# A change to a kernel

A Trainium2 kernel in raw Bass. Each change is traced through the code before it is run; then its result is given, and at the end why.

## The inputs

From the reference program:

~~~python
D_MODEL = 1024
BATCH = 1
SEQ = 512
DEPTH = 1
DEC_BATCH = 8
DEC_SEQ = 16
PAST_LEN = 1024
CHUNK = 64
GM_CHUNK = 128
GM_HEADS = 8
GM_HEAD_DIM = 128
GM_WIDTH = GM_HEADS * GM_HEAD_DIM
SSD_HEADS = 16
SSD_HEAD_DIM = 64
SSD_WIDTH = SSD_HEADS * SSD_HEAD_DIM
SSD_GROUPS = 2
SSD_STATE = 128
CONV_W = 4
CONV_DIM = SSD_WIDTH + 2 * SSD_GROUPS * SSD_STATE
D_MIX = GM_WIDTH + SSD_WIDTH
D_IN_PROJ = 2 * GM_WIDTH + SSD_WIDTH + CONV_DIM + SSD_HEADS
D_FF = 2816
N_MOD = 9
EPS = 1e-6
kernel_name = "hymba_gmlp_ssd_macaron_adaln_stream"
_drawn_inputs = setup_inputs
def setup_inputs(seed: int = 0) -> dict:
    key = jax.random.key(seed)
    ks = jax.random.split(key, 25)
    f32 = jnp.float32
    def nrm(k, shape, s):
        return jax.random.normal(k, shape, f32) * s
    dt0 = jnp.exp(jax.random.uniform(ks[17], (DEPTH, SSD_HEADS), f32, math.log(1e-3), math.log(1e-1)))
    return {
        "x_prompt": nrm(ks[0], (BATCH, SEQ, D_MODEL), 1.0),
        "x_sample": nrm(ks[1], (DEC_BATCH, DEC_SEQ, D_MODEL), 1.0),
        "state_ssm": nrm(ks[2], (DEPTH, DEC_BATCH, SSD_HEADS, SSD_HEAD_DIM, SSD_STATE), 0.1),
        "state_conv": nrm(ks[3], (DEPTH, DEC_BATCH, CONV_W - 1, CONV_DIM), 0.5),
        "c_prompt": nrm(ks[4], (BATCH, D_MODEL), 1.0),
        "c_sample": nrm(ks[5], (DEC_BATCH, D_MODEL), 1.0),
        "w_ada": nrm(ks[6], (DEPTH, D_MODEL, N_MOD * D_MODEL), 0.5 * D_MODEL ** -0.5),
        "b_ada": nrm(ks[7], (DEPTH, N_MOD * D_MODEL), 0.02),
        "norm_g": 1.0 + nrm(ks[8], (DEPTH, 3, D_MODEL), 0.02),
        "ffn_w1": nrm(ks[9], (DEPTH, 2, D_MODEL, 2 * D_FF), D_MODEL ** -0.5),
        "ffn_w2": nrm(ks[10], (DEPTH, 2, D_FF, D_MODEL), D_FF ** -0.5),
        "w_in": nrm(ks[11], (DEPTH, D_MODEL, D_IN_PROJ), D_MODEL ** -0.5),
        "gm_norm_g": 1.0 + nrm(ks[12], (DEPTH, GM_WIDTH), 0.02),
        "gm_ws": nrm(ks[13], (DEPTH, GM_HEADS, GM_CHUNK, GM_CHUNK), GM_CHUNK ** -0.5),
        "gm_b": 1.0 + nrm(ks[14], (DEPTH, GM_HEADS, GM_CHUNK), 0.02),
        "conv_w": nrm(ks[15], (DEPTH, CONV_W, CONV_DIM), CONV_W ** -0.5),
        "conv_b": nrm(ks[16], (DEPTH, CONV_DIM), 0.02),
        "dt_bias": dt0 + jnp.log(-jnp.expm1(-dt0)),
        "a_log": jnp.log(jax.random.uniform(ks[18], (DEPTH, SSD_HEADS), f32, 1.0, 16.0)),
        "d_skip": 1.0 + nrm(ks[19], (DEPTH, SSD_HEADS), 0.1),
        "ssd_norm_g": 1.0 + nrm(ks[20], (DEPTH, SSD_WIDTH), 0.02),
        "w_out": nrm(ks[21], (DEPTH, D_MIX, D_MODEL), D_MIX ** -0.5),
        "final_norm_g": 1.0 + nrm(ks[22], (D_MODEL,), 0.02),
        "w_ada_final": nrm(ks[23], (D_MODEL, 2 * D_MODEL), 0.5 * D_MODEL ** -0.5),
        "b_ada_final": nrm(ks[24], (2 * D_MODEL,), 0.02),
    }
def setup_inputs(seed=0):
    import zlib
    import numpy as np
    out = dict(_drawn_inputs(seed))
    spreads = {}
    factors = {'gm_norm_g': 8.398,
     'gm_b': 46.035,
     'd_skip': 5.295,
     'ssd_norm_g': 32.939,
     'final_norm_g': 2.875,
     'b_ada_final': 2.833}
    for name, (base, spread) in spreads.items():
        noise = np.random.default_rng([zlib.crc32(name.encode()), seed]).standard_normal(out[name].shape)
        drawn = base * np.exp(spread * noise) if base else spread * noise
        out[name] = __import__('jax').numpy.asarray(drawn.astype(out[name].dtype))
    for name, factor in factors.items():
        out[name] = (out[name] * factor).astype(out[name].dtype)
    return out
~~~

## The kernel

This version passes the check below. Parts that the changes do not touch are left out, as marked.

~~~python
from contextlib import ExitStack
import concourse.bass as bass
from concourse import mybir
F32 = mybir.dt.float32
F32R = mybir.dt.float32r
ACT = mybir.ActivationFunctionType
ALU = mybir.AluOpType
AX = mybir.AxisListType
P = 128
D_MODEL = 1024
SEQ = 512
DEC_BATCH = 8
DEC_SEQ = 16
TOK = SEQ + DEC_BATCH * DEC_SEQ
HALF = TOK // 2
BANK = 512
TT = TOK // P
ST = TT - 1
KD = D_MODEL // P
NSTR = 1 + DEC_BATCH
GRP = TOK // DEC_SEQ
D_FF = 2816
FF_TILES = D_FF // P
PARTS = (4, 4, 4, 4, 3, 3)
PART0 = (0, 4, 8, 12, 16, 19)
PLAIN = 2
KQ = KD // 2
WB = KQ * P
SLOTS = 7
# ... lines 30 to 44 left out
MODT = (N_MOD + 2) * KD
# ... lines 46 to 60 left out
PAIR = 2 * DEC_SEQ
ADA_COLS = 2 * P
ADA_FIRST = 2 * D_MODEL // ADA_COLS
# ... lines 64 to 66 left out
FIRST_ROWS = {0: (1,), 1: (2, 3), 2: (4,), 3: (5,), 4: (6,), 5: (7,)}
FIRST_COLS = {0: (0, 1), 1: (2, 3), 3: (4, 5), 5: (6, 7)}
ADA_MAIN = N_MOD * D_MODEL // ADA_COLS
ADA_ALL = (N_MOD + 2) * D_MODEL // ADA_COLS
DUOS = (ADA_ALL - ADA_FIRST) // 2
DUO_GAP = (12, 14)
def trunk_program(nc, x_prompt, x_sample, state_ssm, state_conv, c_prompt, c_sample, w_ada, b_ada, norm_g,
# ... lines 74 to 83 left out
    xT = sb("xT", [P, KD * TOK])
    hn_hi = sb("hn_hi", [P, KD * TOK], F32R)
    hn_lo = sb("hn_lo", [P, KD * TOK], F32R)
# ... lines 87 to 93 left out
    modc = sb("modc", [P, MODT, NSTR])
    gate = sb("gate", [P, 3, KD * GRP])
    par = sb("par", [P, N_PAR])
    ident = sb("ident", [P, P])
    ones_mean = sb("ones_mean", [P, 1])
    ones = sb("ones", [P, P])
    upto = sb("upto", [P, 2, P])
    after = sb("after", [P, 2, P])
    after_r = sb("after_r", [P, 2, P], F32R)
    stream_of = sb("stream_of", [P, DEC_BATCH])
    rT = sb("rT", [P, TOK])
    ssum = sb("ssum", [P, TOK])
    sq = sb("sq", [P, TOK])
    tmp = [sb(f"tmp{i}", [P, TOK]) for i in range(2)]
    tms = [sb(f"tms{i}", [P, P]) for i in range(2)]
    xadd = sb("xadd", [P, TOK])
    eps_t = sb("eps_t", [P, 1])
    rcol = sb("rcol", [P, TT])
# ... lines 112 to 127 left out
    hid_hi = sb("hid_hi", [P, KQ * TOK], F32R, reg)
    hid_lo = sb("hid_lo", [P, KQ * TOK], F32R, reg)
# ... lines 130 to 197 left out
    y_row = sb("y_row", [P, TT, D_MODEL], stack=reg)
    reg.close()
    acc = [ps("acc0", 2 * BANK), ps("acc1", 2 * BANK)]
    pB = ps("pB", 2 * BANK)
    pC = ps("pC", 2 * BANK)
# ... lines 203 to 218 left out
    d_mm, d_row, d_tr, d_sum = sem("d_mm"), sem("d_row"), sem("d_tr"), sem("d_sum")
    ch_mm, ch_row, ch_tr, ch_sum = (
        sem("ch_mm"), sem("ch_row"), sem("ch_tr"), sem("ch_sum"))
    mod_ready = sem("mod_ready")
# ... lines 223 to 227 left out
    blk_hi, blk_lo, blk_done, s_sum = sem("blk_hi"), sem("blk_lo"), sem("blk_done"), sem("s_sum")
    snap, c_sum, silu_done, hidp_done, down_used = (
# ... lines 230 to 232 left out
    x_ready = sem("x_ready")
    hhi_ready, hid_ready = sem("hhi_ready"), sem("hid_ready")
    sq_ready, sq_added = sem("sq_ready"), sem("sq_added")
    rms_mm, rms_sqrt, rcol_ready, r_tr, rinv_ready = (
        sem("rms_mm"), sem("rms_sqrt"), sem("rcol_ready"), sem("r_tr"), sem("rinv_ready"))
    rs_ready, ssum_zero = sem("rs_ready"), sem("ssum_zero")
    half_done, xhalf_ready, sqhalf_ready = sem("half_done"), sem("xhalf_ready"), sem("sqhalf_ready")
    prod_ready, tms_ready = sem("prod_ready"), sem("tms_ready")
# ... lines 241 to 272 left out
    z_tr, z_rowed, row_done, y_out = sem("z_tr"), sem("z_rowed"), sem("row_done"), sem("y_out")
# ... lines 274 to 277 left out
    def tile(t, f):
        return t[:, bass.ds(f * TOK, TOK)]
    def kxn(w, k, n):
        return w[:, 0:k * n].rearrange("p (k n) -> p k n", n=n)
    def mod40(q, f):
        g = gate[:, q, bass.ds(f * GRP, GRP)]
        return g.rearrange("p (h g) -> p h g", h=2).unsqueeze(3).broadcast_to([P, 2, GRP // 2, DEC_SEQ])
# ... lines 285 to 287 left out
        return ap[:, h * HALF:(h + 1) * HALF]
    def wd_of(s, t):
        c, g = divmod(s, SSD_G)
# ... lines 291 to 300 stand in the diff
    def by_stream(ap, n=DEC_SEQ):
        return ap.rearrange("p (b t) -> p b t", t=n)
    ch_rows = [pC[:, i * BANK:i * BANK + ADA_COLS] for i in range(2)]
    q_rows = [pB[:, q * ADA_COLS:(q + 1) * ADA_COLS] for q in range(2)]
    q_cols = [pB[:, BANK + q * 2 * P:BANK + (q + 1) * 2 * P] for q in range(2)]
    ch_cols = [pB[:, i * BANK:i * BANK + 2 * NSTR] for i in range(2)]
    xdt, xds = sq[:, 0:HG * HDIM], xadd[:, 0:HG * HDIM]
# ... lines 308 to 359 left out
    N_PAIR = FF_TILES
    PART_OF = [part for part, kh in enumerate(PARTS) for _ in range(kh)]
    BLK_PAIR, BLK_DOWN, JOB_PAIR, JOB_DOWN, JOB_END = [], [], [], [], []
    for part, kh in enumerate(PARTS):
# ... lines 364 to 370 left out
    NB, JOBS = JOB_END[-1], len(JOB_END)
    SLOT_OF, RAW0 = ((0, 1, 2, 3, 6, 4, 5), (4, 5, 6, 0, 1, 2, 3)), (0, 1)
    FIRST_ROLES = (0, 5, 2, 1, 4, 3, 6)
    BLOCK = {}
# ... lines 375 to 377 left out
    for part, b in enumerate(BLK_DOWN):
# ... lines 379 to 381 left out
    def job_of(b):
        kind, p, j = BLOCK[b]
# ... lines 384 to 395 left out
    def source_of(fi, b):
        kind, p, j = BLOCK[b]
        w = raw[raw_of(fi, job_of(b))]
        if kind == "down":
            c = j % KQ
            return w[:, 0:PARTS[p] * WB].rearrange("p (k n) -> p k n", n=WB)[:, :, c * P:(c + 1) * P]
        if kind == "plain":
            c = (0, 2, 1, 3)[j] if p == 0 else j
            return w[:, c * WB:(c + 1) * WB]
        return (w[:, 0:WB], w[:, 2 * WB:3 * WB], s2w[:, :], w[:, 3 * WB:4 * WB], s1w[:, :], w[:, WB:2 * WB],
                w[:, 0:WB])[j]
    def slot_as(fi, b, lo):
# ... lines 408 to 413 stand in the diff
        return fi * (N_PAIR - PLAIN) + p - PLAIN
    def third_beside(fi, part):
        return fi == 1 and PARTS[part] == KQ - 1
    LOWS_BESIDE = ((0,), (), (), (1,), (2,), (3,), (4,), (5, 6, 7))
    def down_halves(fi, part, d):
        if d == 2 and third_beside(fi, part):
            p = PART0[part] + PARTS[part] - 1
# ... lines 421 to 459 left out
    def after_first(i):
        return not isinstance(i, int) or i > 0
    def evacuated(eng, n, i=0):
# ... lines 463 to 469 stand in the diff
            eng.wait_ge(s, v)
    block = top.enter_context(nc.Block())
    @block.sync
    def _(sp):
        def first_col(col):
            return col if isinstance(col, int) else sp.snap(col)
        def load_unit(n, i, rows, col):
            col = first_col(col)
            wait(sp, wlo_done, n - 1 + i * 2)
            if isinstance(i, int) and n < 2:
                sp.wait_ge(blk_lo, JOB_END[JOBS - 2])
            k = KD
            sp.dma_start(kxn(wraw[n % 2], k, P), rows[:, :, bass.ds(col, P)]).then_inc(w_in_sb[n % 2], 16)
        def load_duo(duo, js=range(2)):
            m = ADA_FIRST + 2 * duo
            src, c = (wada, m) if m < ADA_MAIN else (wadaf, m - ADA_MAIN)
            if duo == DUO_GAP[0] + 1:
                sp.wait_ge(blk_done, BLK_DOWN[-1])
# ... lines 488 to 724 left out
    def _(pe):
        mm = nc.tensor.matmul
        def unit(n, i, hi, lo, k_ready, ks=None):
            p, kt = n % 2, KD
            wh, wl = (kxn(weights(n, i, t, kt * P), kt, P) for t in range(2))
            ks = range(kt) if ks is None else ks
# ... lines 731 to 742 left out
        def unit_by_halves(n, i, hi, lo, k_ready):
            p, kt = n % 2, KD
# ... lines 745 to 747 left out
            for h in range(2):
# ... lines 749 to 754 left out
                if h == 0:
                    last.then_inc(half_done, 1)
# ... lines 757 to 763 left out
        def two_units(n, k_ready):
            for k in range(KD):
# ... lines 766 to 769 left out
                for d in range(2):
                    unit(n + d, 0, hn_hi, hn_lo, lambda k: None, ks=(k,))
        def hn_wait(m):
            return lambda k: pe.wait_ge(hn_ready, m * KD + k + 1)
# ... lines 774 to 788 stand in the diff
                        pe.wait_ge(sqhalf_ready, j + 1)
                    elif c == HALF // P:
                        pe.wait_ge(sq_ready, m * KD)
                    last = mm(out[:, c * P:(c + 1) * P], sq[:, c * P:(c + 1) * P],
                              ones_mean[:, 0:1].broadcast_to([P, P]), start=False, stop=(c >= ST - 1))
            last.then_inc(rms_mm, 1)
        def spread_r(m):
            pe.wait_ge(rcol_ready, m + 1)
            out = pC if m else acc[0]
            for c in (ST, *range(ST)):
                last = nc.tensor.transpose(out[:, c * P:(c + 1) * P], rcol[:, c:c + 1].broadcast_to([P, P]), ident[:, :])
                if c == ST:
                    last.then_inc(r_tr, 1)
            last.then_inc(r_tr, 1)
        def to_tokens(out, src, used, v):
            wait(pe, used, v)
# ... lines 805 to 877 left out
        def plain_first(fi):
            g = fi * NB
            order = [j // 2 + KQ * (j % 2) for j in range(KD)] if fi else FIRST_TILE
            rows, cols = (FIRST_ROWS, FIRST_COLS) if fi == 0 else ({}, {})
# ... lines 882 to 923 left out
        def product(fi, b, out, block, first, groups=None):
# ... lines 925 to 970 left out
        def first_downs(fi, part):
            b, kt, third = fi * NB + BLK_DOWN[part], PARTS[part], third_beside(fi, part)
            other = kt - 1 if kt == KQ - 1 else kt - 2
            pe.wait_ge(hid_ready, fi * N_PAIR + PART0[part] + kt - 1)
            for stretch in range(2):
                for d in range(3 if third else 2):
                    end = other if d else kt - 1
                    ks = range(end, kt) if stretch else range(end)
# ... lines 979 to 981 left out
                    if 0 in ks:
                        pe.wait_ge(blk_lo, b + d + 1)
                        if d == 0:
                            wait(pe, down_used, (fi * len(PARTS) + part) * KD)
                        elif d == 1:
                            pe.wait_ge(c_sum, 3 * (wino_before(fi, PART0[part] + kt - 1) + 1))
                    elif d == 0:
                        pe.wait_ge(hid_ready, fi * N_PAIR + PART0[part] + kt)
# ... lines 990 to 993 left out
                    for k, t, h in left:
                        last = mm(a[h], w[t // 2][:, k, :],
                                  (hid_hi, hid_lo)[t % 2][:, k * TOK + h * HALF:k * TOK + (h + 1) * HALF],
# ... lines 997 to 1020 stand in the diff
            pe.wait_ge(blk_lo, fi * NB + b + 1)
            if d == 1:
                pe.wait_ge(c_sum, 3 * (wino_before(fi, PART0[part] + kt - 1) + 1))
            else:
                wait(pe, down_used, before + max(d - 1 - int(third_beside(fi, part) and d < 5), 0))
            halves_first = part == len(PARTS) - 1 and d == KD - 1
            w = [slot_as(fi, b, lo) for lo in range(2)]
# ... lines 1028 to 1039 stand in the diff
                          (hid_hi, hid_lo)[t % 2][:, k * TOK + h * HALF:k * TOK + (h + 1) * HALF],
                          start=(k == 0 and t == 0), stop=(k == kt - 1 and t == 2))
                if halves_first and h == 0 and k == kt - 1 and t == 2:
                    last.then_inc(half_done, 1)
            last.then_inc(blk_done, 1)
        def ffn(fi):
            cols = None
            for part, kh in enumerate(PARTS):
                for p in range(PART0[part], PART0[part] + kh):
# ... lines 1049 to 1056 left out
                    cols = DUO_ROWS[fi].get(p)
                    if cols is not None:
                        duo_rows(cols)
# ... lines 1060 to 1065 stand in the diff
                    down(fi, part, d)
                    if d == 0:
                        duo_cols(cols)
# ... lines 1069 to 1076 left out
        pe.wait_ge(d_sum, DUO_GAP[0])
# ... lines 1078 to 1299 left out
        for d in range(2):
            unit(U_OG + d, 0, gm_hi, gm_lo, lambda k: pe.wait_ge(gm_ready, KD - 1), ks=range(KD - 1))
# ... lines 1302 to 1313 left out
        def oy(i):
            for d in range(2):
                unit(U_OY + d, i, hn_hi, hn_lo, lambda k: pe.wait_ge(yfm_split, k + 1))
        repeat(pe, None, 0, 0, KD // 2 - 1, oy)
        unit(U_OY + KD - 2, 0, hn_hi, hn_lo, lambda k: None)
        unit_by_halves(U_OY + KD - 1, 0, hn_hi, hn_lo, lambda k: None)
        mean_square(3)
        spread_r(3)
# ... lines 1322 to 1334 stand in the diff
        A = nc.scalar.activation
        def hi(n, i=0):
            if isinstance(i, int) and n + 2 * i >= U_END:
# ... lines 1338 to 1340 left out
            if isinstance(i, int) and n < 2:
                act.wait_ge(blk_done, NB - 3 + n)
            if not isinstance(i, int) or n + 2 * i not in (U_X + 2, U_OG + 2):
                wait(act, unit_done, i * 2 + (n - 1))
            A(weights(n, i, 0, w), wraw[p][:, 0:w], ACT.Copy).then_inc(whi_done, 1)
        def done(n, i=0):
            act.wait_ge(unit_done, i * 2 + (n + 1))
        def blk(fi, b):
            if b >= NB:
                return
            kind, p, j = BLOCK[b]
            if kind == "wino" and j in S_AT:
                act.wait_ge(s_sum, 4 * wino_before(fi, p) + (FIRST_S_AT if p == PLAIN else S_AT)[j])
            elif fi == 0 and kind == "plain" and p == 0:
                act.wait_ge(first_in[j // 2], 32)
# ... lines 1356 to 1362 stand in the diff
        def rms_root(m):
            act.wait_ge(rms_mm, m)
            A(rcol[:, :], pC[:, 0:TOK].rearrange("p (c x) -> p c x", x=P)[:, :, 0], ACT.Sqrt, bias=eps_t[:, 0:1]
              ).then_inc(rms_sqrt, 1)
        def copy_r(m):
            src = pC if m else acc[0]
            act.wait_ge(r_tr, 2 * m + 1)
            A(rT[:, SEQ:TOK], src[:, SEQ:TOK], ACT.Copy).then_inc(rs_ready, 1)
            act.wait_ge(r_tr, 2 * m + 2)
# ... lines 1372 to 1385 stand in the diff
            act.wait_ge(x_ready, ready)
            A(half_of(sq, 1), half_of(tile(xT, KD - 1), 1), ACT.Square).then_inc(sq_ready, 1)
        def norm(m, hn0, shift):
            for f in range(KD):
                b = modc[:, shift + f, 0:1]
                act.wait_ge(prod_ready, prod0[0] + f + 1)
                act.wait_ge(tms_ready, tms0[0] + f + 1)
                A(tile(hn_hi, f), tmp[f % 2][:, :], ACT.Identity, bias=b).then_inc(nhi_ready, 1)
# ... lines 1394 to 1396 left out
        def shifted(fi, order, j, shift):
            t, k = hn_f(order[j])[:, 0:SEQ], shift + order[j]
            act.wait_ge(prod_ready, prod0[0] + j + 1)
            if fi == 0:
                act.wait_ge(mod_ready, j // 2 + 1)
            A(t, t, ACT.Identity, bias=modc[:, k, 0:1], scale=modc[:, KD + k, 0:1]).then_inc(hnf_ready, 1)
        def high(fi, order, j):
            act.wait_ge(hnf_ready, fi * KD + j + 1)
            act.wait_ge(tms_ready, tms0[0] + j + 1)
            A(tile(hn_hi, order[j]), hn_f(order[j]), ACT.Copy).then_inc(nhi_ready, 1)
# ... lines 1407 to 1509 left out
        def wino_pair(fi, p):
# ... lines 1511 to 1549 left out
            if p == PLAIN:
                if p in DUO_ROWS[fi]:
                    duo_row(DUO_ROWS[fi][p])
                act.wait_ge(c_sum, 3 * n + 1)
                snapshot("s0", x_bank[(p + 1) % 2], SLOTS + 1)
            else:
                act.wait_ge(c_sum, 3 * (n + 1))
            A(silg[:, 0:HALF], c11, ACT.Silu)
            act.wait_ge(blk_done, fi * NB + b + 7)
            A(silg[:, HALF:TOK], x, ACT.Silu).then_inc(silu_done, 1)
# ... lines 1560 to 1562 left out
        def ffn(fi, squares):
            last_part = len(PARTS) - 1
            for part, kh in enumerate(PARTS):
# ... lines 1566 to 1571 left out
                        duo_row(DUO_ROWS[fi][p])
                if part == last_part and fi == 0:
                    act.wait_ge(setup_in, 16 * (7 + 3))
# ... lines 1575 to 1599 stand in the diff
        blk(0, 4)
        ffn(0, 0)
        rms_root(1)
        copy_r(1)
        act.wait_ge(mod_ready, 5)
# ... lines 1605 to 1609 left out
        A(stT[:, :, :], pB[:, BANK:BANK + CT * 24].rearrange("p (j r) -> p j r", r=24), ACT.Copy).then_inc(st_done, 1)
        done(U_X)
        A(split2(sq[0:2 * QUAD, :]), halves(pC)[0:2 * QUAD], ACT.Copy).then_inc(dt_rowed, 1)
        def softplus():
# ... lines 1614 to 1616 left out
            A(dt_e[:, :], dt_e[:, :], ACT.Ln, bias=1.0).then_inc(dt_e_ready, 1)
# ... lines 1618 to 1687 left out
        def make_bblk(g):
            act.wait_ge(*((seg_done, TT * SSD_G) if g else (st_mm, ST * SSD_G)))
            for b in range(DEC_BATCH):
                last = A(bblk[g][:, b * NSTATE:(b + 1) * NSTATE], btm[:, ST, g * P:(g + 1) * P], ACT.Copy,
                         scale=stream_of[:, b:b + 1])
# ... lines 1693 to 1774 left out
        for f in range(KD):
            act.wait_ge(yp_ready, f + 1)
            A(tile(hn_hi, f), tmp[f % 2][:, :], ACT.Copy).then_inc(yhi_ready, 1)
# ... lines 1778 to 1781 left out
        for f in range(KD):
            if f:
                hi(U_OY + f + 1)
            wait(act, sq_added, ADDED0[3] + f)
# ... lines 1786 to 1790 left out
            act.wait_ge(x_ready, x0[0] + f + 1)
            A(sq[:, :], tile(xT, f), ACT.Square).then_inc(sq_ready, 1)
        x0[0] += KD
        rms_root(3)
        blk(1, 3)
        copy_r(3)
        norm_ffn(6 * KD)
        for q in range(2):
# ... lines 1799 to 1807 stand in the diff
        st = Steps(dve, dve_step)
        def lo(n, i=0):
            if isinstance(i, int) and n + 2 * i >= U_END:
# ... lines 1811 to 1817 left out
        def add_gated(n, i, f, q, count_x):
# ... lines 1819 to 1826 left out
            if count_x:
                ins.then_inc(x_ready, 1)
# ... lines 1829 to 1838 left out
        def add_samples(x):
            return V.tensor_tensor(out=x[:, SEQ:TOK], in0=x[:, SEQ:TOK], in1=xadd[:, SEQ:TOK], op=ALU.add)
        def add_gated_by_halves(m, a, q, finished, used, after_first_half):
            x = tile(xT, KD - 1)
            dve.wait_ge(half_done, LAST_SQUARE[m] + 1)
            gated_prompt(x, a, q, KD - 1, 0, HALF).then_inc(xhalf_ready, 1)
            after_first_half()
            dve.wait_ge(*finished)
            gated_samples(a, q, KD - 1)
            gated_prompt(x, a, q, KD - 1, HALF, SEQ).then_inc(used[0], 1)
            dve.wait_ge(*used)
            add_samples(x).then_inc(x_ready, 1)
# ... lines 1851 to 1875 left out
        def blk(fi, b):
            if b >= NB:
                return
            kind, p, j = BLOCK[b]
            w = raw[raw_of(fi, job_of(b))]
            if kind == "wino":
                n = wino_before(fi, p)
                first_sums(fi, b)
                if j == 1 and p > PLAIN:
                    third_sum(fi, b)
                if j == 3:
                    dve.wait_ge(s_sum, 4 * n + 3)
                    dve.wait_ge(blk_lo, fi * NB + b - 2)
                    s_add(w[:, 0:WB], w[:, WB:2 * WB], s2w[:, :], ALU.subtract)
            dve.wait_ge(blk_hi, fi * NB + b + 1)
            V.tensor_tensor(out=slot_as(fi, b, 1), in0=source_of(fi, b), in1=slot_as(fi, b, 0).bitcast(F32),
                            op=ALU.subtract).then_inc(blk_lo, 1)
            if kind == "wino":
                last_low[j] = fi * NB + b + 1
        def add_square(k, square=sq):
            dve.wait_ge(sq_ready, k + 1)
            V.tensor_tensor(out=ssum[:, :], in0=ssum[:, :], in1=square[:, :], op=ALU.add).then_inc(sq_added, 1)
        def r_of(m):
            dve.wait_ge(rms_sqrt, m + 1)
            V.reciprocal(out=rcol[:, :], in_=rcol[:, :]).then_inc(rcol_ready, 1)
# ... lines 1901 to 1907 left out
        def first_samples(j):
            f = FIRST_TILE[j]
            tv = by_stream(hn_f(f)[:, SEQ:TOK])
            scale, shift = (modc[:, q + f, 1:NSTR].unsqueeze(2).broadcast_to([P, DEC_BATCH, DEC_SEQ]) for q in (KD, 0))
# ... lines 1912 to 1974 left out
        V.tensor_reduce(out=quadsum[:, :], in_=ident[:, :].rearrange("p (q c) -> p c q", c=QUAD),
                        axis=AX.X, op=ALU.add).then_inc(quads_done, 1)
# ... lines 1977 to 1985 left out
        def duo_sum(duo):
# ... lines 1987 to 1990 left out
            bias = b_col[:, base:base + 4].rearrange("p (j t) -> p j t", t=2).unsqueeze(3)
# ... lines 1992 to 2087 left out
        def wino_pair(fi, p, cols):
# ... lines 2089 to 2115 left out
            V.tensor_tensor(out=c22, in0=snaps["s2"], in1=snaps["p7"], op=ALU.add).then_inc(c_sum, 1)
            blk(fi, b + 11)
            if p > PLAIN:
                dve.wait_ge(blk_done, fi * NB + b + 6)
                dve.wait_ge(hidp_done, fi * N_PAIR + p)
                V.tensor_tensor(out=c11, in0=snaps["s0"], in1=w_bank, op=ALU.add).then_inc(c_sum, 1)
            blk(fi, b + 12)
            first_sums(fi, b + 14)
            dve.wait_ge(silu_done, fi * N_PAIR + p + 1)
            dve.wait_ge(c_sum, 3 * n + 2 + int(p == PLAIN))
# ... lines 2126 to 2128 left out
        def down(fi, part, d, q, between):
            b, last = fi * NB + BLK_DOWN[part] + d, part == len(PARTS) - 1
            used = (down_used, (fi * len(PARTS) + part) * KD + d + 1)
            a = down_halves(fi, part, d)
# ... lines 2133 to 2139 stand in the diff
            gated_samples(a, q, d)
            gated_prompt(x, a, q, d, 0, HALF)
            gated_prompt(x, a, q, d, HALF, SEQ).then_inc(down_used, 1)
            dve.wait_ge(*used)
            ins = add_samples(x)
            if last:
# ... lines 2146 to 2151 stand in the diff
                for p in range(PART0[part], PART0[part] + kh):
                    if p < PLAIN:
                        plain_pair(fi, p)
# ... lines 2155 to 2160 left out
                if part == 0 and fi == 0:
                    dve.wait_ge(d_sum, 2)
                    spread_gate(0, 0.5)
                if part == 2 and fi == 1:
                    dve.wait_ge(d_sum, DUOS)
# ... lines 2166 to 2185 stand in the diff
                        duo_sum(cols)
                        cols = None
                    if part == len(PARTS) - 1 and d == 2 and fi == 0:
                        dve.wait_ge(d_sum, DUO_GAP[0])
                        spread_gate(1, 1.0)
                        v = modc[:, 3 * KD:4 * KD, :]
# ... lines 2192 to 2195 left out
                        ins.then_inc(mod_ready, 1)
# ... lines 2197 to 2204 left out
        V.tensor_tensor(out=dtw[:, :, QUAD:2 * QUAD], in0=dtw_raw[:, :, :],
                        in1=dtw[:, :, 0:QUAD].bitcast(F32), op=ALU.subtract).then_inc(dtw_ready, 1)
# ... lines 2207 to 2303 left out
        V.tensor_tensor(out=dt_er[:, :], in0=dt_a[:, :], in1=dt_z, op=ALU.subtract).then_inc(dta_lo, 1)
# ... lines 2305 to 2337 left out
        def make_cblk(g):
            C = bcf[:, SSD_G + g, SEQ:TOK].rearrange("p (q t) -> p q t", t=PAIR)
            rows = cblk[g].rearrange("p (q t) -> p q t", t=2 * PAIR)
# ... lines 2341 to 2401 left out
        for kind, src in enumerate((pB, pC)):
# ... lines 2403 to 2407 left out
        def v_norm(h, between=None):
# ... lines 2409 to 2428 left out
        def gm_out(h):
            bias = gm_bias[:, bass.ds(h * P, P)]
# ... lines 2431 to 2482 left out
        for f in range(KD):
# ... lines 2484 to 2490 left out
            if f:
                lo(U_OY + f + 1)
            add_gated(U_OY + f, 0, f, 1, True)
            add_square(2 * KD + f)
        r_of(3)
        blk(1, 3)
# ... lines 2497 to 2517 stand in the diff
           "d_skip", "ssd_norm_g", "w_out", "final_norm_g", "w_ada_final", "b_ada_final")
_OUTPUTS = (("y_prompt", (1, SEQ, D_MODEL)), ("y_sample", (DEC_BATCH, DEC_SEQ, D_MODEL)),
            ("ssm_prompt", (1, 1, HEADS, HDIM, NSTATE)), ("conv_prompt", (1, 1, CONV_W - 1, CONV_DIM)),
            ("ssm_sample", (1, DEC_BATCH, HEADS, HDIM, NSTATE)),
            ("conv_sample", (1, DEC_BATCH, CONV_W - 1, CONV_DIM)),
            ("gm_v_sample", (1, DEC_BATCH, DEC_SEQ, D_MODEL)))
# ... lines 2524 to 2538 left out
~~~

## The check

Each version is built for the chip and then run in the instruction-level simulator with its race detector on. The run must end, and the outputs must be finite and agree with the reference within bounds. A version can fail by a data race, a semaphore race, a deadlock, NaN or inf, wrong values, a read of memory that it has not written, or a refusal by the build. The simulator fills memory that was never written with NaN and refuses most reads of bytes that still belong to an earlier tile.

## Change 1, to the kernel above

~~~diff
--- before.py
+++ after.py
@@ -291,10 +291,16 @@
         h0 = c * HEADS + g * HG
         return dict(out=wd[t][:, :, :], in0=upto[:, int(c == ST), :].unsqueeze(1).broadcast_to([P, HG, P]),
                     in1=dt_hl[t][:, h0:h0 + HG].bitcast(F32).unsqueeze(2).broadcast_to([P, HG, P]), op=ALU.mult)
-    HALF_ROWS = [(h, c) for h in range(2) for c in range(ST)] + [(h, ST) for h in range(2)]
-    z_bank_of = lambda f: pC if f == KD - 1 else pB
+    SPLIT = 2 * P
+    LATE = ST - 1
+    LATE_ROWS = [(h, c) for c in (2, 3, ST) for h in range(2)]
+    HALF_ROWS = LATE_ROWS + [(h, c) for h in range(2) for c in range(2)]
+    banks = [t[:, i * BANK:(i + 1) * BANK] for t in (acc[0], acc[1], pB, pC) for i in range(2)]
+    LATE_BANK = (2, 3, 4, 5, 6, 1, 0, 7)
+    EARLY_BANK = (4, 5)
+    z_bank_out, sum_bank = banks[2], banks[3]
     R_TURNS = 8
-    shift_rows = acc
+    shift_rows = (acc[0], pC)
     sh_wide = sraw[1][:, 0:D_MODEL]
     def by_group(ap3):
         return ap3.rearrange("p h (g t) -> p h g t", t=DEC_SEQ)
@@ -408,6 +414,8 @@
         kind, p, j = BLOCK[b]
         if kind != "down":
             return slot_of(fi, b, lo, WB)
+        if fi == 1 and b == NB - 1:
+            return hn_lo[:, lo * PARTS[p] * P:(lo + 1) * PARTS[p] * P].rearrange("p (k n) -> p k n", n=P)
         return slot_of(fi, b, lo, PARTS[p] * P).rearrange("p (k n) -> p k n", n=P)
     S_AT, FIRST_S_AT = {1: 2, 2: 3, 4: 1, 6: 4}, {1: 3, 2: 2, 4: 1, 6: 4}
     def wino_before(fi, p):
@@ -463,7 +471,7 @@
         eng.wait_ge(acc_free[n % 2], i + (n // 2 + 1))
     def all_evacuated(eng, p, n):
         eng.wait_ge(acc_free[p], (n + 1 - p) // 2)
-    LAST_SQUARE = {1: 0, 3: 1, 4: 2}
+    LAST_SQUARE = {1: 0, 3: 1}
     ADDED0 = (0, 0, KD - 1, 2 * KD - 1, 3 * KD - 2)
     def wait(eng, s, v):
         if not isinstance(v, int) or v > 0:
@@ -774,15 +782,10 @@
         def mean_square(m):
             out = pC
             j = LAST_SQUARE.get(m)
-            pe.wait_ge(sq_added, ADDED0[m] + KD - (j is not None) - (m == 4))
+            pe.wait_ge(sq_added, ADDED0[m] + KD - (j is not None))
             for c in range(TT):
                 last = mm(out[:, c * P:(c + 1) * P], ssum[:, c * P:(c + 1) * P], ones_mean[:, 0:1].broadcast_to([P, P]),
                           start=(c in (0, ST)), stop=(j is None and c >= ST - 1))
-            if m == 4:
-                pe.wait_ge(sq_ready, m * KD - 1)
-                for c in range(TT):
-                    mm(out[:, c * P:(c + 1) * P], rT[:, c * P:(c + 1) * P], ones_mean[:, 0:1].broadcast_to([P, P]),
-                       start=False, stop=False)
             if j is not None:
                 for c in range(TT):
                     if c == 0:
@@ -997,24 +1000,101 @@
                                   start=(k == 0 and t == 0), stop=(k == kt - 1 and t == 2))
                     if kt - 1 in ks:
                         last.then_inc(blk_done, 1)
-        TURNS = {3: {12: 0}, 4: {12: 1}, 5: {6: 2}, 6: {0: 3, 12: 4}, 7: {9: 5}}
-        def z_tile(f):
+        def late_z(f):
             pe.wait_ge(prod_ready, 3 * KD + f + 1)
             pe.wait_ge(tms_ready, 3 * KD + f + 2)
-            if f == KD - 1:
-                pe.wait_ge(rms_sqrt, 5)
-            else:
-                wait(pe, z_rowed, f)
-            for c in range(TT):
-                last = nc.tensor.transpose(z_bank_of(f)[:, c * P:(c + 1) * P], tmp[f % 2][:, c * P:(c + 1) * P],
+            if f == 0:
+                pe.wait_ge(down_used, (2 * len(PARTS) - 1) * KD + LATE_BANK.index(2) + 1)
+            wait(pe, z_rowed, f)
+            for i in range(LATE):
+                last = nc.tensor.transpose(z_bank_out[:, i * P:(i + 1) * P], tmp[f % 2][:, SPLIT + i * P:SPLIT + (i + 1) * P],
                                            ident[:, :])
             last.then_inc(z_tr, 1)
-        def shift_row(kind, fs=range(KD)):
-            pe.wait_ge(down_used, 2 * len(PARTS) * KD - 1 + kind)
-            for f in fs:
+        def early_z(f):
+            pe.wait_ge(prod_ready, 4 * KD + f + 1)
+            pe.wait_ge(z_rowed, KD + f)
+            for i in range(2):
+                last = nc.tensor.transpose(z_bank_out[:, i * P:(i + 1) * P], tmp[f % 2][:, i * P:(i + 1) * P], ident[:, :])
+            last.then_inc(z_tr, 1)
+        def token_sums(c0, n, added, squared):
+            pe.wait_ge(sq_added, added)
+            for i in range(n):
+                mm(sum_bank[:, i * P:(i + 1) * P], ssum[:, (c0 + i) * P:(c0 + i + 1) * P],
+                   ones_mean[:, 0:1].broadcast_to([P, P]), start=(i == 0), stop=False)
+            pe.wait_ge(sq_ready, squared)
+            for i in range(n):
+                last = mm(sum_bank[:, i * P:(i + 1) * P], sq[:, (c0 + i) * P:(c0 + i + 1) * P],
+                          ones_mean[:, 0:1].broadcast_to([P, P]), start=False, stop=(i == n - 1))
+            last.then_inc(rms_mm, 1)
+        def shift_row(kind):
+            for f in range(KD):
                 v = sh_wide[:, f * P:(f + 1) * P] if kind else modc[:, 9 * KD + f, 0:1].broadcast_to([P, P])
                 last = nc.tensor.transpose(shift_rows[kind][:, f * P:(f + 1) * P], v, ident[:, :])
             last.then_inc(r_tr, 1)
+        def last_downs():
+            part = len(PARTS) - 1
+            b, kt, ready = NB + BLK_DOWN[part], PARTS[part], N_PAIR + PART0[part]
+            used0 = (2 * len(PARTS) - 1) * KD
+            def down_of(d, ks, a, c, n):
+                w = [slot_as(1, BLK_DOWN[part] + d, lo) for lo in range(2)]
+                for k in ks:
+                    for t in range(3):
+                        last = mm(a[:, 0:n], w[t // 2][:, k, :], (hid_hi, hid_lo)[t % 2][:, k * TOK + c:k * TOK + c + n],
+                                  start=(k == 0 and t == 0), stop=(k == kt - 1 and t == 2))
+                return last
+            def late(d, ks):
+                return down_of(d, ks, banks[LATE_BANK[d]], SPLIT, TOK - SPLIT)
+            def early(d):
+                if d < 2:
+                    pe.wait_ge(down_used, used0 + LATE_BANK.index(EARLY_BANK[d]) + 1)
+                else:
+                    pe.wait_ge(x_ready, 3 * KD + d - 1)
+                down_of(d, range(kt), banks[EARLY_BANK[d % 2]], 0, SPLIT).then_inc(half_done, 1)
+            pe.wait_ge(hid_ready, ready + kt - 1)
+            pe.wait_ge(down_used, used0)
+            pe.wait_ge(d_sum, DUOS)
+            for d in range(5):
+                pe.wait_ge(blk_lo, b + d + 1)
+                late(d, range(kt - 1))
+            pe.wait_ge(hid_ready, ready + kt)
+            for d in range(5):
+                late(d, (kt - 1,)).then_inc(blk_done, 1)
+            pe.wait_ge(c_sum, 3 * (wino_before(1, N_PAIR - 1) + 1))
+            pe.wait_ge(silu_done, 2 * N_PAIR)
+            for d in range(5, KD):
+                pe.wait_ge(blk_lo, b + d + 1)
+                late(d, range(kt)).then_inc(blk_done, 1)
+                for f in ((0,), (1, 2), (3,))[d - 5]:
+                    late_z(f)
+            early(0)
+            late_z(4)
+            early(1)
+            late_z(5)
+            late_z(6)
+            pe.wait_ge(mod_ready, 6)
+            pe.wait_ge(down_used, used0 + LATE_BANK.index(0) + 1)
+            shift_row(0)
+            late_z(7)
+            early(2)
+            pe.wait_ge(down_used, used0 + 4)
+            token_sums(2, LATE, ADDED0[4] + KD - 1, 4 * KD)
+            pe.wait_ge(down_used, used0 + KD)
+            shift_row(1)
+            early(3)
+            early(4)
+            early_z(0)
+            early_z(1)
+            early(5)
+            early_z(2)
+            early(6)
+            early_z(3)
+            early_z(4)
+            early(7)
+            early_z(5)
+            early_z(6)
+            pe.wait_ge(rms_sqrt, 5)
+            token_sums(0, 2, ADDED0[4] + 2 * (KD - 1), 5 * KD)
+            early_z(7)
         def down(fi, part, d):
             b, kt, a = BLK_DOWN[part] + d, PARTS[part], down_halves(fi, part, d)
             before = (fi * len(PARTS) + part) * KD
@@ -1028,12 +1108,7 @@
             ks = [(k, t, h) for k in range(kt) for t in range(3) for h in range(2)]
             if halves_first:
                 ks.sort(key=lambda x: x[2])
-            turned = {}
-            if fi == 1 and part == len(PARTS) - 1 and d > 2:
-                turned = TURNS[d]
-            for j, (k, t, h) in enumerate(ks):
-                if j in turned:
-                    z_tile(turned[j])
+            for k, t, h in ks:
                 if d == 0 and t == 0 and h == 0 and k in (0, kt - 1):
                     pe.wait_ge(hid_ready, fi * N_PAIR + PART0[part] + (kt if k else kt - 1))
                 last = mm(a[h], w[t // 2][:, k, :],
@@ -1060,6 +1135,9 @@
                     if fi == 1 and p == 0:
                         duo_cols(DUO_GAP[1])
                         duo_cols(DUO_GAP[1] + 1)
+                if fi == 1 and part == len(PARTS) - 1:
+                    last_downs()
+                    continue
                 if cols is None:
                     first_downs(fi, part)
                 for d in range(2 + int(third_beside(fi, part)) if cols is None else 0, KD):
@@ -1322,13 +1400,6 @@
         for q in range(2):
             duo_rows(DUO_GAP[1] + q)
         ffn(1)
-        mean_square(4)
-        pe.wait_ge(mod_ready, 6)
-        shift_row(0, range(KD // 2))
-        z_tile(KD - 2)
-        z_tile(KD - 1)
-        shift_row(0, range(KD // 2, KD))
-        shift_row(1)
     @block.scalar
     def _(act):
         st = Steps(act, act_step)
@@ -1356,7 +1427,7 @@
             else:
                 act.wait_ge(raw_in[raw_of(fi, job_of(b))], raw_count(fi, job_of(b)))
             if b >= SLOTS:
-                act.wait_ge(blk_done, fi * NB + b - SLOTS + 1)
+                act.wait_ge(blk_done, fi * NB + b - SLOTS + 1 - int(fi == 1 and b == NB - 1))
             elif fi:
                 act.wait_ge(unit_done, U_OY if b < 3 else U_END)
             A(slot_as(fi, b, 0), source_of(fi, b), ACT.Copy).then_inc(blk_hi, 1)
@@ -1372,14 +1443,58 @@
             A(rT[:, 0:SEQ], src[:, 0:SEQ], ACT.Copy).then_inc(rinv_ready, 1)
         def sqrt_table():
             A(warm[:, :], eps_t[:, :], ACT.Sqrt)
-        def z_prompt(f):
+        def late_prompt(f):
             wait(act, z_tr, f - 1)
-            A(tmp[f % 2][:, 0:SEQ], xT[:, f * TOK:f * TOK + SEQ], ACT.Copy, scale=modc[:, 10 * KD + f, 0:1]
+            A(tmp[f % 2][:, SPLIT:SEQ], xT[:, f * TOK + SPLIT:f * TOK + SEQ], ACT.Copy, scale=modc[:, 10 * KD + f, 0:1]
               ).then_inc(prod_ready, 1)
-        def z_row(f):
+        def late_row(f):
             act.wait_ge(z_tr, f + 1)
-            A(y_row[:, :, f * P:(f + 1) * P], z_bank_of(f)[:, 0:TOK].rearrange("p (c n) -> p c n", c=TT), ACT.Copy
+            A(y_row[:, 2:TT, f * P:(f + 1) * P], z_bank_out[:, 0:LATE * P].rearrange("p (c n) -> p c n", c=LATE), ACT.Copy
               ).then_inc(z_rowed, 1)
+        def late_square(d):
+            wait(act, sq_added, ADDED0[4] + d - 1)
+            act.wait_ge(x_ready, 2 * KD + d + 1)
+            A((rT, sq)[d % 2][:, SPLIT:TOK], xT[:, d * TOK + SPLIT:(d + 1) * TOK], ACT.Square).then_inc(sq_ready, 1)
+        def early_prompt(f):
+            if f >= 2:
+                act.wait_ge(z_tr, KD + f - 1)
+            A(tmp[f % 2][:, 0:SPLIT], xT[:, f * TOK:f * TOK + SPLIT], ACT.Copy, scale=modc[:, 10 * KD + f, 0:1]
+              ).then_inc(prod_ready, 1)
+        def early_row(f):
+            act.wait_ge(z_tr, KD + f + 1)
+            A(y_row[:, 0:2, f * P:(f + 1) * P], z_bank_out[:, 0:SPLIT].rearrange("p (c n) -> p c n", c=2), ACT.Copy
+              ).then_inc(z_rowed, 1)
+        def early_square(d):
+            act.wait_ge(x_ready, 3 * KD + d + 1)
+            if d >= 2:
+                act.wait_ge(sq_added, ADDED0[4] + KD - 2 + d)
+            A((rT, sq)[d % 2][:, 0:SPLIT], xT[:, d * TOK:d * TOK + SPLIT], ACT.Square).then_inc(sq_ready, 1)
+        def token_root(n, c0, m):
+            act.wait_ge(rms_mm, m)
+            A(rcol[:, c0:c0 + n], sum_bank[:, 0:n * P].rearrange("p (c x) -> p c x", x=P)[:, :, 0], ACT.Sqrt,
+              bias=eps_t[:, 0:1]).then_inc(rms_sqrt, 1)
+        def last_downs():
+            blk(1, NB - 1)
+            act.wait_ge(mod_ready, 6)
+            for d in range(KD):
+                late_square(d)
+                if d >= 2:
+                    late_row(d - 2)
+                late_prompt(d)
+            late_row(6)
+            early_square(0)
+            early_prompt(0)
+            late_row(7)
+            early_square(1)
+            early_prompt(1)
+            token_root(LATE, 2, 4)
+            for d in range(2, KD):
+                early_square(d)
+                early_row(d - 2)
+                early_prompt(d)
+            early_row(6)
+            token_root(2, 0, 5)
+            early_row(7)
         def last_square(m, ready):
             act.wait_ge(xhalf_ready, LAST_SQUARE[m] + 1)
             A(half_of(sq, 0), half_of(tile(xT, KD - 1), 0), ACT.Square).then_inc(sqhalf_ready, 1)
@@ -1575,25 +1690,21 @@
                     st.done(A(vecs[:, 1, :], vecs[:, 1, :], ACT.Exp))
                 if part == last_part:
                     sqrt_table()
+                if part == last_part and fi == 1:
+                    last_downs()
+                    continue
                 for d in range(KD):
                     blk(fi, BLK_DOWN[part] + d + 7)
                     if part < last_part:
                         continue
                     if fi == 0 and d in (5, 6):
                         hi(d - 5)
-                    if fi == 1 and d > 2:
-                        for n in {3: (0,), 4: (1, 2), 5: (3,), 6: (4,), 7: (5,)}[d]:
-                            z_row(n)
                     wait(act, sq_added, squares + d - fi)
                     if d == KD - 1:
-                        last_square((1, 4)[fi], x0[0] + d + 1)
+                        last_square(1, x0[0] + d + 1)
                         continue
                     act.wait_ge(x_ready, x0[0] + d + 1)
-                    A((rT if fi == 1 and d % 2 == 0 else sq)[:, :], tile(xT, d), ACT.Square).then_inc(sq_ready, 1)
-                    if fi == 1:
-                        if d == 0:
-                            act.wait_ge(mod_ready, 6)
-                        z_prompt(d)
+                    A(sq[:, :], tile(xT, d), ACT.Square).then_inc(sq_ready, 1)
             x0[0] += KD
         x0 = [0]
         norm_first()
@@ -1799,9 +1910,6 @@
             duo_row(DUO_GAP[1] + q)
         blk(1, 4)
         ffn(1, ADDED0[4])
-        rms_root(4)
-        z_row(KD - 2)
-        z_row(KD - 1)
     @block.vector
     def _(dve):
         V = nc.vector
@@ -2133,7 +2241,7 @@
             if last:
                 wait(dve, x_ready, 2 * KD * fi + d)
             if last and d == KD - 1:
-                add_gated_by_halves((1, 4)[fi], a, q, (blk_done, b + 1), used, between)
+                add_gated_by_halves(1, a, q, (blk_done, b + 1), used, between)
                 return
             dve.wait_ge(blk_done, b + 1)
             x = tile(xT, d)
@@ -2146,6 +2254,57 @@
                 ins.then_inc(x_ready, 1)
             else:
                 st.done(ins)
+        def part_square(k, square, a, b, added):
+            dve.wait_ge(sq_ready, k + 1)
+            dve.wait_ge(sq_added, ADDED0[4] + added)
+            V.tensor_tensor(out=ssum[:, a:b], in0=ssum[:, a:b], in1=square[:, a:b], op=ALU.add).then_inc(sq_added, 1)
+        def rows(c, a, b):
+            return V.scalar_tensor_tensor(out=y_row[:, c, a:b], in0=y_row[:, c, a:b], scalar=rcol[:, c:c + 1],
+                                          in1=shift_rows[int(c == ST)][:, a:b], op0=ALU.mult, op1=ALU.add)
+        def rows_of(hc):
+            for h, c in hc:
+                rows(c, h * BANK, (h + 1) * BANK).then_inc(row_done, 1)
+        def token_r(c0, n, m):
+            dve.wait_ge(rms_sqrt, m)
+            V.reciprocal(out=rcol[:, c0:c0 + n], in_=rcol[:, c0:c0 + n]).then_inc(rcol_ready, 1)
+            dve.wait_ge(rcol_ready, m)
+        def last_downs(q):
+            part = len(PARTS) - 1
+            b, used0 = NB + BLK_DOWN[part], (2 * len(PARTS) - 1) * KD
+            for d in range(KD):
+                a, x = banks[LATE_BANK[d]], tile(xT, d)
+                n = SEQ - SPLIT
+                dve.wait_ge(x_ready, 2 * KD + d)
+                dve.wait_ge(blk_done, b + d + 1)
+                g = gate[:, q, (d + 1) * GRP - DEC_BATCH:(d + 1) * GRP].unsqueeze(2).broadcast_to([P, DEC_BATCH, DEC_SEQ])
+                V.tensor_tensor(out=by_stream(xadd[:, SEQ:TOK]), in0=by_stream(a[:, n:n + P]), in1=g, op=ALU.mult)
+                V.scalar_tensor_tensor(out=x[:, SPLIT:SEQ], in0=a[:, 0:n], scalar=gate[:, q, d * GRP:d * GRP + 1],
+                                       in1=x[:, SPLIT:SEQ], op0=ALU.mult, op1=ALU.add).then_inc(down_used, 1)
+                dve.wait_ge(down_used, used0 + d + 1)
+                add_samples(x).then_inc(x_ready, 1)
+                if d == 0:
+                    blk(1, NB - 1)
+                if d:
+                    part_square(3 * KD + d - 1, (rT, sq)[(d - 1) % 2], SPLIT, TOK, d - 1)
+            for d in range(KD):
+                a, x = banks[EARLY_BANK[d % 2]], tile(xT, d)
+                dve.wait_ge(x_ready, 3 * KD + d)
+                dve.wait_ge(half_done, len(LAST_SQUARE) + d + 1)
+                V.scalar_tensor_tensor(out=x[:, 0:SPLIT], in0=a[:, 0:SPLIT], scalar=gate[:, q, d * GRP:d * GRP + 1],
+                                       in1=x[:, 0:SPLIT], op0=ALU.mult, op1=ALU.add).then_inc(x_ready, 1)
+                if d:
+                    part_square(4 * KD + d - 1, (rT, sq)[(d - 1) % 2], 0, SPLIT, KD - 2 + d)
+                if d == 3:
+                    token_r(2, LATE, 5)
+                    dve.wait_ge(r_tr, R_TURNS + 2)
+                    dve.wait_ge(z_rowed, KD)
+                if 3 <= d < 6:
+                    rows_of(LATE_ROWS[2 * (d - 3):2 * (d - 2)])
+            token_r(0, 2, 6)
+            dve.wait_ge(z_rowed, KD + KD // 2)
+            rows_of(HALF_ROWS[6:8])
+            dve.wait_ge(z_rowed, 2 * KD)
+            rows_of(HALF_ROWS[8:10])
         def ffn(fi, q, sq0):
             cols = None
             for part, kh in enumerate(PARTS):
@@ -2166,20 +2325,13 @@
                     norm_scale(R_FINAL, 10 * KD).then_inc(mod_ready, 1)
                 if part == len(PARTS) - 1:
                     dve.wait_ge(ssum_zero, 1 + 2 * fi)
+                if part == len(PARTS) - 1 and fi == 1:
+                    last_downs(q)
+                    continue
                 for d in range(KD):
                     down(fi, part, d, q, lambda: add_square(sq0 + KD - 2 - fi, sq))
-                    if part == len(PARTS) - 1 and fi == 1:
-                        if d == KD - 1:
-                            dve.wait_ge(x_ready, 2 * KD + d + 1)
-                            dve.wait_ge(z_tr, d - 1)
-                            V.tensor_scalar(out=tmp[d % 2][:, 0:SEQ], in0=xT[:, d * TOK:d * TOK + SEQ],
-                                            scalar1=modc[:, 10 * KD + d, 0:1], scalar2=None, op0=ALU.mult
-                                            ).then_inc(prod_ready, 1)
                     if part == len(PARTS) - 1 and 0 < d < KD - 1:
-                        if fi == 0:
-                            add_square(sq0 + d - 1)
-                        elif d < KD - 2:
-                            add_square(sq0 + d - 1, (rT, sq)[(d - 1) % 2])
+                        add_square(sq0 + d - 1)
                     for n in LOWS_BESIDE[d] if third_beside(fi, part) else (d,):
                         blk(fi, BLK_DOWN[part] + n + 7)
                     if d == 0 and cols is not None:
@@ -2497,21 +2649,6 @@
         norm_ffn(3)
         blk(1, 4)
         ffn(1, 2, 3 * KD)
-        r_of(4)
-        dve.wait_ge(rcol_ready, 5)
-        def rows(c, a, b):
-            return V.scalar_tensor_tensor(out=y_row[:, c, a:b], in0=y_row[:, c, a:b], scalar=rcol[:, c:c + 1],
-                                          in1=shift_rows[int(c == ST)][:, a:b], op0=ALU.mult, op1=ALU.add)
-        for n, (h, c) in enumerate(HALF_ROWS):
-            if n == 0:
-                dve.wait_ge(r_tr, R_TURNS + 1)
-                dve.wait_ge(z_rowed, KD // 2)
-            if n == ST:
-                dve.wait_ge(r_tr, R_TURNS + 2)
-                dve.wait_ge(z_rowed, KD)
-            if n == 2 * ST:
-                dve.wait_ge(r_tr, R_TURNS + 3)
-            rows(c, h * BANK, (h + 1) * BANK).then_inc(row_done, 1)
     top.close()
 _INPUTS = ("x_prompt", "x_sample", "state_ssm", "state_conv", "c_prompt", "c_sample", "w_ada", "b_ada", "norm_g",
            "ffn_w1", "ffn_w2", "w_in", "gm_norm_g", "gm_ws", "gm_b", "conv_w", "conv_b", "dt_bias", "a_log",
~~~

### Trace

1. Hunks in order.
- Helpers: `HALF_ROWS` is reordered. `SPLIT=256`, `LATE=3`, `banks`, `LATE_BANK`, `EARLY_BANK`, `z_bank_out` and `sum_bank` are new. `shift_rows` becomes (acc[0], pC).
- `slot_as`: block NB-1 of fi=1 moves into `hn_lo`.
- `LAST_SQUARE` and `mean_square` lose m=4.
- PE: `late_z`, `early_z`, `token_sums`, a whole-row `shift_row` and `last_downs` are new. `TURNS` and the tail go.
- ACT: late/early prompt, row and square, `token_root`, `last_downs`, and a blk_done wait lower by one.
- DVE: `part_square`, `rows_of`, `token_r`, `last_downs`. The old tail goes.

2. Geometry. TOK=640, TT=5, ST=4. A late down covers columns 256..639, 384 fp32 in one bank. An early down covers 0..255. Banks 0..7 are acc0, acc1, pB, pC by halves. Late d=0..7 takes banks 2,3,4,5,6,1,0,7 and early alternates 4,5. Each fits the 512-column limit. On DVE `n`=256, so `a[:, n:n+P]` is tokens 512..639, and the gate slice ends at (d+1)*40, the eight sample groups. Shapes agree.

3. Does the last weight block have legal space? `hn_lo[:, lo*384:(lo+1)*384]` gives [P,3,128], matching `source_of` for three k. ACT waits blk_done NB+(NB-1)-7 = 2NB-8, meaning every block before BLK_DOWN[-1], so all products reading `hn_lo` are complete. DVE writes the low half after blk_hi, and PE waits `blk_lo, b + d + 1`. Down block 0 keeps its slot, so early(0) can read it again.

4. Bank reuse. early(0) waits used0+`LATE_BANK.index(4)`+1 = used0+3, early(1) used0+4, the late reads of banks 4 and 5. early(2) waits x_ready 25, which early 0 raises; early(7) waits 30, raised by early 5. late_z(0) waits used0+1 for bank 2. token_sums on bank 3 follows used0+4, covering d=1. shift_row(0) waits used0+7, freeing banks 1 and 0. shift_row(1) waits used0+8, freeing 6 and 7. The sample multiply reads its bank before the instruction that raises `down_used` on the same FIFO engine. No bank is shared across engines unordered here.

5. Are banks 2..6 free when late d=0..4 begin, before pair 21 is finished? PE waits hid_ready for pair 20, down_used 88 and d_sum DUOS. The old `first_downs` opened d=0 and d=2, four banks, without c_sum, and only d=1 waited for it. The new code opens a fifth bank early and leaves 1,0,7 behind c_sum and silu_done. The definitions of `x_bank`, `w_bank` and `down_halves` are left out, so the fifth bank is not decided by a printed line.

6. Accumulation bits. Each late bank has start at k=0,t=0 only, and the k=2 pass adds. In `token_sums` the i=0 start clears the bank's bits; i=1,2 without start find them clear and overwrite; the `sq` pass adds. This is the idiom in the Trainium skill's PSUM page for one start per bank. The second call waits `rms_sqrt, 5`, so ACT has read the first.

7. Square counts. sq_added starts at 22. Late adds seven, reaching 29 = ADDED0[4]+KD-1; early adds seven, reaching 36 = 22+14. sq_ready starts at 24: late ends at 32, early at 40. Late d=1 waits 25 for square 0, late d=7 waits 31; early d=1 waits 33, early d=7 waits 39. late_square(2) waits sq_added 23 before rewriting rT; early_square(2) waits 30, exactly the first early add. Square 7 is in `sq` in both halves, which `token_sums` reads. Early and late column ranges of rT, sq and ssum are disjoint.

8. Other counters. half_done has 2 increments (fi=0's last down and U_OY), and DVE waits 3+d. x_ready starts at 16, goes to 24 late and 32 early. rms_mm waits 4 and 5; rms_sqrt reaches 5 and 6; rcol_ready likewise, since m=3 left four. r_tr goes 8, 9, 10, and DVE waits R_TURNS+2=10. All have one incrementing engine in this phase.

9. Can late cycle? ACT d=2 needs z_tr 1: late_z(0), behind late(5), needs prod_ready 25 and tms_ready 26. The tms_ready writer for the samples is left out and unchanged. ACT d=5 needs late_z(3), behind late(7), which needs the last blk_lo; DVE issues that at d=0. ACT d=6 needs late_z(4) behind early(0), freed at used0+3. late_z(6) waits z_rowed 6, from late_row(5), whose z_tr 6 is late_z(5), already issued. late_row(6) precedes late_z(7)'s need of z_rowed 7. No cycle.

10. Can early cycle? token_root(LATE) sits after early_square(1), needing x_ready 26; PE gives early(0), early(1), early(2), then token_sums. DVE d=2 needs half_done 5 and sq_ready 34, both earlier. DVE d=3 needs early(3), behind shift_row(1), then sq_ready 35 from ACT after token_root. PE early(5) follows early_z(1), which needs z_rowed 9: early_row(0) after early_square(2), x_ready 27. early(7) follows early_z(4), needing z_rowed 12: early_row(3) after early_square(5), x_ready 30 from DVE d=5. early_z(6) needs z_rowed 14, behind early_square(7), x_ready 32 from early(7). token_sums(0,2) needs 36 and 40, both present; early_z(7) needs z_rowed 15. The chain ends.

11. tmp reuse: early_prompt(0), (1) write columns 0..255 while late transposes read 256 upward, disjoint. early_prompt(2) waits z_tr 9, which is early_z(0). late_prompt(7) waits z_tr 6, which is late_z(5). Closed by counts.

12. Rows. At d=3,4,5 DVE takes the six LATE_ROWS after z_rowed 8. `HALF_ROWS[6:8]` are (0,0),(0,1) after z_rowed 12, four early tiles covering columns 0..511; the last two wait for 16. rcol[:,0:2] is written by ACT and the late rows on DVE read columns 2..4, separate bytes. DVE reads acc[0] and pC, which PE no longer writes. The output DMAs using HALF_ROWS and row_done are left out.

13. `y_row` is now written while the slots of downs 0..2 and hid are still to be read by early downs. The old code also wrote it with hid live and later slots live; the region layout is left out, so an overlap with the early slots is undecided though unlikely.

14. Weighing: every printed count and the cross-engine order closes. The riskiest new access is the fifth early bank (pC's first) in step 5, then the `hn_lo` slot, which the 2NB-8 blk_done wait closes. Should it fail, a race on a PSUM bank would be met first. The forecast is a pass.

Verdict before the run: it passes the check (chance of passing: 82 in 100).

### Result

The version passed the check. It also gave the right result on a Trainium2 chip.

## Why change 1 passed

A near version failed with a data race:

~~~text
RaceCondition: Single-core race (core 0)
READ(ssum) without proper synchronization with prior op WRITE(ssum) which is DVE instruction #1754, but this READ is only synchronized with DVE instructions through #1753.
Prior Instruction I-17056 : DVE TensorTensor wait:S[sq_ready]>=33 out=[dt.float32@ssum_set:[[640, 128], [1, 256]]] in=[dt.float32@ssum_set:[[640, 128], [1, 256]], dt.float32@rT_set:[[640, 128], [1, 256]]] op=AluOpType.add  update:S[sq_added]++1
[cut]
~~~

From that version to this one:

~~~diff
--- before.py
+++ after.py
@@ -2255,6 +2255,7 @@
             else:
                 st.done(ins)
-        def part_square(k, square, a, b):
+        def part_square(k, square, a, b, added):
             dve.wait_ge(sq_ready, k + 1)
+            dve.wait_ge(sq_added, ADDED0[4] + added)
             V.tensor_tensor(out=ssum[:, a:b], in0=ssum[:, a:b], in1=square[:, a:b], op=ALU.add).then_inc(sq_added, 1)
         def rows(c, a, b):
@@ -2285,5 +2286,5 @@
                     blk(1, NB - 1)
                 if d:
-                    part_square(3 * KD + d - 1, (rT, sq)[(d - 1) % 2], SPLIT, TOK)
+                    part_square(3 * KD + d - 1, (rT, sq)[(d - 1) % 2], SPLIT, TOK, d - 1)
             for d in range(KD):
                 a, x = banks[EARLY_BANK[d % 2]], tile(xT, d)
@@ -2293,5 +2294,5 @@
                                        in1=x[:, 0:SPLIT], op0=ALU.mult, op1=ALU.add).then_inc(x_ready, 1)
                 if d:
-                    part_square(4 * KD + d - 1, (rT, sq)[(d - 1) % 2], 0, SPLIT)
+                    part_square(4 * KD + d - 1, (rT, sq)[(d - 1) % 2], 0, SPLIT, KD - 2 + d)
                 if d == 3:
                     token_r(2, LATE, 5)
~~~

Within each of the two loops `part_square` adds into the same `ssum` columns on every trip after d=0 (256..639 late, 0..255 early), so each add after a loop's first reads what the previous one wrote on the same engine. `dve.wait_ge(sq_added, ADDED0[4] + added)` orders them. With `ADDED0[4]` = 22 and `KD - 2 + d`, the early adds d=1, 2, 7 wait for 29, 30, 35, exactly the adds issued before each.

The near version lacks that wait. Its message names a write of 256 columns of `ssum`, waiting `sq_ready` >= 33: k = 4*8+0, the early add of d=1. The reader is cut off; likely it is the early add of d=2. That trip waits `x_ready` for 26, raised by the d=1 `scalar_tensor_tensor` just before the named add, which fits "through #1753" while the write is #1754. Its `sq_ready` wait for 34 comes from `early_square(1)`, which needs only `x_ready` 26. Neither covers the add.

The deciding rule behind the message: a same-engine read on VectorE needs a wait or an explicit drain covering the write. The Trainium skill's Vector engine page agrees that the DRAIN after every DVE op does not make read-after-write safe, but says one intervening DVE op removed the stale read. The d=2 `scalar_tensor_tensor` intervenes, so harm on a chip is doubtful; the near version there is not run.

The trace in hindsight. No step decided the real risk. Step 7 counts `sq_added` correctly but never asks what orders one DVE add to `ssum` after another, and does not quote the new wait; step 14 speaks only of "cross-engine order" and ranks the fifth bank as riskiest.

Step 5 is false in "opened d=0 and d=2, four banks, without c_sum": in the printed `first_downs` loop d=2 is queued after d=1's `c_sum` wait, so only d=0 precedes it, two halves, unless the left-out lines reorder d.

Steps 5 and 13 rested on left-out bank and region layouts, step 9 on an unseen `tms_ready` writer, step 12 on unseen output DMAs. The pass, with a right result on the chip, settles those doubts for this build.

To carry over. When a change splits an accumulation on VectorE into adds over the same columns, check that before each add stands an explicit drain or a wait that covers the previous add: on a semaphore raised by that add itself, by a later compute instruction of that engine, or by another engine that had itself waited for that add; a wait raised by the instruction before that add does not cover it.
